# A change to a kernel

A Trainium2 kernel in raw Bass. Each change is traced through the code before it is run; then its result is given, and at the end why.

## The inputs

From the reference program:

~~~python
D_MODEL = 1024
BATCH = 1
SEQ = 1024
DEPTH = 1
DEC_BATCH = 1
DEC_SEQ = 1024
PAST_LEN = 128
MIX_W = D_MODEL
POOL_W = MIX_W // 2
N_POOL = 4
POOL_GROUP = POOL_W // N_POOL
POOL_WINDOWS = (2, 4, 8, 16)
HEAD_DIM = 64
N_HEADS = (MIX_W - POOL_W) // HEAD_DIM
N_KV = 2
GROUP = N_HEADS // N_KV
Q_W = N_HEADS * HEAD_DIM
KV_W = N_KV * HEAD_DIM
IN_W = POOL_W + Q_W + 2 * KV_W
AX_DIM = HEAD_DIM // 2
ROPE_THETA = 10000.0
GRID_W = 64
Q_BLOCK = 128
D_FF = ((8 * D_MODEL // 3 + 255) // 256) * 256
PLE_DIM = 256
EPS = 1e-6
kernel_name = "hybrid_pool_gqa_axial_encoder"
_drawn_inputs = setup_inputs
def setup_inputs(seed: int = 0) -> dict:
    key = jax.random.key(seed)
    ks = jax.random.split(key, 24)
    f32 = jnp.float32
    def nrm(k, shape, scale):
        return jax.random.normal(k, shape, f32) * scale
    def gain(k, shape):
        return 1.0 + 0.05 * jax.random.normal(k, shape, f32)
    return {
        "x_prompt": nrm(ks[0], (BATCH, SEQ, D_MODEL), 1.0),
        "x_sample": nrm(ks[1], (DEC_BATCH, DEC_SEQ, D_MODEL), 1.0),
        "p_prompt": nrm(ks[2], (DEPTH, BATCH, SEQ, PLE_DIM), 1.0),
        "p_sample": nrm(ks[3], (DEPTH, DEC_BATCH, DEC_SEQ, PLE_DIM), 1.0),
        "ln_mix_pre": gain(ks[4], (DEPTH, D_MODEL)),
        "ln_mix_post": gain(ks[5], (DEPTH, D_MODEL)),
        "w_in": nrm(ks[6], (DEPTH, D_MODEL, IN_W), D_MODEL ** -0.5),
        "pool_w": nrm(ks[7], (DEPTH, N_POOL, POOL_GROUP, POOL_GROUP), POOL_GROUP ** -0.5),
        "pool_scale": gain(ks[8], (DEPTH, POOL_W)),
        "q_norm": gain(ks[9], (DEPTH, HEAD_DIM)),
        "k_norm": gain(ks[10], (DEPTH, HEAD_DIM)),
        "w_out": nrm(ks[11], (DEPTH, MIX_W, D_MODEL), MIX_W ** -0.5),
        "ln_ffn_pre": gain(ks[12], (DEPTH, D_MODEL)),
        "ln_ffn_post": gain(ks[13], (DEPTH, D_MODEL)),
        "w_gate": nrm(ks[14], (DEPTH, D_MODEL, D_FF), D_MODEL ** -0.5),
        "w_up": nrm(ks[15], (DEPTH, D_MODEL, D_FF), D_MODEL ** -0.5),
        "w_down": nrm(ks[16], (DEPTH, D_FF, D_MODEL), D_FF ** -0.5),
        "w_ple_proj": nrm(ks[17], (DEPTH, PLE_DIM, D_MODEL), PLE_DIM ** -0.5),
        "w_ple_gate": nrm(ks[18], (DEPTH, D_MODEL, D_MODEL), D_MODEL ** -0.5),
        "b_ple_gate": nrm(ks[19], (DEPTH, D_MODEL), 0.02),
    }
def setup_inputs(seed=0):
    import zlib
    import numpy as np
    out = dict(_drawn_inputs(seed))
    spreads = {}
    factors = {'q_norm': 8.0, 'k_norm': 8.0, 'b_ple_gate': 29.053}
    for name, (base, spread) in spreads.items():
        noise = np.random.default_rng([zlib.crc32(name.encode()), seed]).standard_normal(out[name].shape)
        drawn = base * np.exp(spread * noise) if base else spread * noise
        out[name] = __import__('jax').numpy.asarray(drawn.astype(out[name].dtype))
    for name, factor in factors.items():
        out[name] = (out[name] * factor).astype(out[name].dtype)
    return out
~~~

## The kernel

This version passes the check below. Parts that the changes do not touch are left out, as marked.

~~~python
import itertools
from collections import namedtuple
from contextlib import ExitStack
import numpy as np
import concourse.bass as bass
from concourse import mybir
F32 = mybir.dt.float32
F32R = mybir.dt.float32r
BF16 = mybir.dt.bfloat16
ALU = mybir.AluOpType
ACT = mybir.ActivationFunctionType
AX = mybir.AxisListType
P = 128
D = 1024
SEQ = 1024
NSEQ = 2
KT = D // P
NT = SEQ // P
# ... lines 19 to 34 left out
CH = 512
NCH = NSEQ * SEQ // CH
NP = 7
# ... lines 38 to 42 left out
NJ = DFF // P // 2
DPART = ((2, 3, 3, 3), (3, 3, 3, 2))
# ... lines 45 to 52 left out
        for part in range(len(DPART[s])):
# ... lines 54 to 56 left out
UNITS = ffn_units()
NU = len(UNITS)
NST = NU * NP
LASTP = len(DPART[0]) - 1
FIRST_OF = {u.fill: u.n for u in reversed(UNITS)}
NG = NJ
# ... lines 63 to 77 left out
USES = []
for _f in (0, 5):
    USES += [("piece", 0)] * (NP * len(fill_pieces(_f)))
    if _f == 5:
        POST_SQ = len(USES)
# ... lines 83 to 85 left out
PLE_USE = len(USES)
USES += [("piece", 0)] * (2 + KT)
PIECES = tuple(itertools.accumulate([0] + [kind == "piece" for kind, _ in USES]))
FILL_PIECE = {0: 0, 5: NP * len(fill_pieces(0))}
FILL_SLOTS = 6
def fill_landed(f, q):
    slot = q % FILL_SLOTS
# ... lines 93 to 95 left out
HI_USES = 5
def hi_landed(slot, uses):
    return 16 * len(range(slot, uses, 3))
# ... lines 99 to 107 left out
def misc_schedule():
# ... lines 109 to 113 left out
    return {k: n for n, k in enumerate(order)}
# ... lines 115 to 117 left out
def encoder_layer(nc, x, xt, p, ident_d, cos_d, sin_d, edge_d, g_mix_pre, g_mix_post, w_in, pool_w,
                  pool_scale, q_norm, k_norm, w_out, g_ffn_pre, g_ffn_post, w_gate, w_up, w_down,
                  w_proj, w_pgate, b_pgate, y):
    x1t_d = nc.dram_tensor("x1_turned", (NCH, P, KT, CH), F32, kind="Internal").ap()
    h2f_d = nc.dram_tensor("h2_forms", (NSEQ, P, NP, KG, CH), F32, kind="Internal").ap()
    fff_d = nc.dram_tensor("ff_forms", (NSEQ, P, NP, NJ, 2, CH), F32, kind="Internal").ap()
    f_d = nc.dram_tensor("f_turned", (NSEQ, P, KT, SEQ), F32, kind="Internal").ap()
    c_d = nc.dram_tensor("mix_turned", (NSEQ, P, KT, SEQ), F32, kind="Internal").ap()
    u_d = nc.dram_tensor("pool_turned", (P, NPOOL, SEQ), F32, kind="Internal").ap()
# ... lines 127 to 132 stand in the diff
        def sem(name):
            return top.enter_context(nc.semaphore(name))
        def sb(stack, name, shape, dt=F32):
            return stack.enter_context(nc.sbuf_tensor(name, shape, dt))
        ps = top.enter_context(nc.psum_tensor("ps", [P, 8, 512], F32))
# ... lines 138 to 147 left out
        waited = {e: sem(f"waited_{n}") for n, e in enumerate(
            (nc.sync, nc.gpsimd, nc.tensor, nc.scalar, nc.vector))}
        def alone(e):
            e.sem_inc(waited[e], 1)
# ... lines 152 to 257 left out
        acc = sb(s_acc, "acc", [P, 8, 2, CH])
# ... lines 259 to 268 left out
        graw = sb(s_ple, "graw", [P, 2, KT * P])
        x2o_1 = sb(s_ple, "x2o_1", [P, 2, SEQ], F32R)
        s_xw = ExitStack()
        xw = sb(s_xw, "xw", [P, 3, SEQ])
# ... lines 273 to 291 left out
        ev = sb(two, "ev", [P, 3, 2, CH])
        g11 = sb(two, "g11", [P, CH])
        stg = sb(two, "stg", [P, 3, 2 * CH])
# ... lines 295 to 300 left out
        S = {n: sem(n) for n in (
# ... lines 302 to 315 left out
            "xr_in0", "xr_in1", "g_hi", "g_split", "gate_done",
            "prod_done", "y_ready", "y_st0", "y_st1",
            "x2_hi", "x2_split", "x2_free", "xb_in0", "xb_in1", "sq_done0", "fx_done",
            "fold_in", "fold_hi", "fold_split", "fold_done", "fold_out", "fold_st",
            "pads_set", "u_st0", "u_st1", "q_st0", "q_st1")}
        later = {**{f"op_in{i}": (f"strip_in{i}", 32) for i in range(NP)}, "fhi_out0": ("strip_in7", 32),
# ... lines 322 to 330 left out
                 "p_in": ("fold_st", 16 * NPOOL),
                 "fb_in": ("fold_in", 16 * NPOOL),
                 "pp_hi": ("fold_hi", NPOOL),
# ... lines 334 to 339 stand in the diff
                 **{f"pl_out{b}": (f"xa_in{b}", 16 * NT) for b in range(2)}}
        def on(name):
            return S[later[name][0]]
        def at_least(name, n):
            return on(name), later[name][1] + n
# ... lines 345 to 357 left out
                    raw_block(u, 0, 1), sum_block(u, 1), raw_block(u, 1, 1))[i]
        def half_landed(u, m):
            h = 2 * u.n + m
# ... lines 361 to 366 stand in the diff
            if s:
                return (x2o_0, x2o_1, x2e)[k][:, e]
            return x2f[:, k, e] if k < 3 else (x2h, x2l)[e][:, k - 3]
        def fill_slot(q):
            slot = q % FILL_SLOTS
            return stg[:, slot] if slot < 3 else fhi[:, slot - 3].rearrange("p x n -> p (x n)").bitcast(F32)
# ... lines 373 to 382 left out
        def ctraw(n):
            return stg[:, n % 2] if n > 1 else wraw[:, 0, n * D:(n + 1) * D]
        block = top.enter_context(nc.Block())
        @block.sync
        def _(sp):
            def const(dst, src):
                sp.dma_start(dst, src).then_inc(consts_in, 16)
# ... lines 390 to 418 left out
            def second_out(n):
                t, b = n - NT, n % 2
                sp.wait_ge(S["u_stored"], n + 1)
# ... lines 422 to 451 left out
            def scales_through(hc):
                sp.wait_ge(*at_least("scales_made", hc + 1))
                sp.dma_start(r_d[hc], recip[:, hc % 2]).then_inc(on("scales_out"), 16)
            def scales_in(hc):
                sp.wait_ge(*at_least("scales_out", 16 * (hc + 1)))
                sp.wait_ge(*at_least("o_scaled", hc))
                sp.dma_start(scales[own_rows(hc)], r_d[hc].rearrange("p t -> (p t)").partition_broadcast(HD))\
                    .then_inc(on("scales_in"), 16)
            def cross(hc):
                sp.wait_ge(S["o_out"], hc + 1)
                sp.wait_ge(S["o_added"], hc)
                sp.dma_start(crossed[own_rows(hc)], ot[other_rows(hc)]).then_inc(on("crossed_in"), 16)
            def attended_out(hc):
                h, half = divmod(hc, 2)
                sp.wait_ge(*at_least("o_scaled", hc + 1))
                sp.dma_start(c_d[h // NH, own_rows(hc), KG + h % NH // 2, half * 512:(half + 1) * 512],
                             atb[own_rows(hc), half]).then_inc(on(f"at_out{half}"), 16)
            def pooled_out(job):
                s, (k, half) = job // NH, divmod(job % NH, 2)
                sp.wait_ge(S["m_ready"], job + 1)
                sp.dma_start(c_d[s, :, k, half * 512:(half + 1) * 512], plb[:, half]).then_inc(on(f"pl_out{half}"), 16)
# ... lines 473 to 553 left out
            def stage_in(use, src):
                kind, n = USES[max(use - 3, POST_SQ - 1)]
                if kind == "piece":
                    sp.wait_ge(S["stg_free"], PIECES[max(use - 2, POST_SQ)])
                else:
                    sp.wait_ge(S["x2_out"], 16 * (n + 1))
                dst = stg[:, use % 3, 0:src.shape[1] * src.shape[2]]
                sp.dma_start(dst.rearrange("p (k n) -> p k n", n=src.shape[2]), src)\
                    .then_inc(S[f"stg_in{use % 3}"], 16)
            def fill_in(f, i):
                s, part = divmod(f, 5)
                if part:
                    k0, nk = DPART0[s][part - 1], DPART[s][part - 1]
                    sp.wait_ge(S["step_done"], NP * (FIRST_OF[f] - 1) + i + 1)
                    sp.dma_start(reg[:, 0:nk, i].rearrange("p k e n -> p k (e n)").bitcast(F32),
                                 fff_d[s, :, FORM[i], k0:k0 + nk].rearrange("p k e n -> p k (e n)"))\
                        .then_inc(on(f"op_in{i}"), 16)
# ... lines 571 to 573 left out
            def piece_in(f, q):
                i, n = divmod(q, len(fill_pieces(f)))
                k, size = fill_pieces(f)[n]
                if q >= FILL_SLOTS:
                    sp.wait_ge(S["stg_free"], FILL_PIECE[f] + q - FILL_SLOTS + 1)
                elif f and q < 3:
                    sp.wait_ge(S["stg_free"], FILL_PIECE[f])
                elif f:
                    sp.wait_ge(*at_least(f"fhi_out{q - 3}", hi_landed(q - 3, HI_USES * NG)))
                    sp.wait_ge(S["f_lo"], 4 * NG)
                elif q in (3, 4):
                    sp.wait_ge(S["mix_done"], 2 * (NSEQ * NT - 1))
                sp.dma_start(fill_slot(q).rearrange("p (k n) -> p k n", n=CH), h2f_d[f // 5, :, FORM[i], k:k + size, :])\
                    .then_inc(on(f"fs_in{q % FILL_SLOTS}"), 16)
            def forms_landed(f):
                s, part = divmod(f, 5)
                pairs = DPART0[s][part - 1] + DPART[s][part - 1]
                for k in (1, 2):
                    sp.wait_ge(S[f"ev_out{k}"], 16 * EV_OUT[k][FIRST_OF[5 * s] + pairs])
                sp.wait_ge(S["g11_out"], 16 * (NG * s + pairs))
                for k in range(3):
                    sp.wait_ge(*at_least(f"fhi_out{k}", hi_landed(k, HI_USES * (NG * s + pairs))))
            def ff_rows(u, at, forms, e):
                return fff_d[u.seq, :, at:at + forms, u.j, e, :]
            def hi_out(u, r):
                n = NG * u.seq + u.j
                slot = (HI_USES * n + r) % 3
# ... lines 601 to 605 left out
                src = fhi[:, slot] if forms == 2 else fhi[:, slot, 0:1]
                sp.dma_start(ff_rows(u, at, forms, e), src.bitcast(F32)).then_inc(on(f"fhi_out{slot}"), 16)
            def lo_out(u, r):
                n = NG * u.seq + u.j
                sp.wait_ge(S["f_lo"], 4 * n + r + 1)
                if r == 0:
                    sp.dma_start(ff_rows(u, 0, 1, 1), g11[:].unsqueeze(1)).then_inc(S["g11_out"], 16)
                else:
                    sp.dma_start(ff_rows(u, (0, 3, 1)[r], 2, 1), ev[:, r]).then_inc(S[f"ev_out{r}"], 16)
# ... lines 615 to 624 stand in the diff
                n = m % KT
                return w_pgate[:, n * P:(n + 1) * P].rearrange("(k p) n -> p k n", p=P)
# ... lines 627 to 633 stand in the diff
                else:
                    sp.wait_ge(S["g_split"], m - 1)
                sp.dma_start(graw[:, m % 2].rearrange("p (k n) -> p k n", n=P), gate_tile(m))\
                    .then_inc(S[f"ple_in{m % 2}"], 16)
            def proj_in(m):
                n = m % KT
                if m < 2:
                    sp.wait_ge(S["g11_out"], 16 * NG * NSEQ)
                else:
                    sp.wait_ge(*at_least("ps_split", m - 1))
                sp.dma_start(praw[:, m % 2].rearrange("p (k n) -> p k n", n=P),
                             w_proj[:, n * P:(n + 1) * P].rearrange("(k p) n -> p k n", p=P))\
                    .then_inc(on(f"pr_in{m % 2}"), 16)
            def tokens_in(s):
                if s:
                    sp.wait_ge(*at_least("pp_split", 1))
                else:
                    sp.wait_ge(S["w_split"], NST)
# ... lines 652 to 659 stand in the diff
                    if n == 0:
                        for k in range(3):
                            sp.wait_ge(S[f"ev_out{k}"], 16 * EV_OUT[k][FIRST_OF[5]])
                    stage_in(POST_SQ + n, f_d[0, :, n, :].rearrange("p (t n) -> p t n", t=2))
                if 6 <= u.j <= 9:
# ... lines 665 to 668 left out
                    if i in (2, 5):
                        sp.wait_ge(S["x2_sum"], n + 1)
                        sp.dma_start(x2_d[0, :, n, :], stg[:, (POST_X2 + 2 * n) % 3, :]).then_inc(S["x2_out"], 16)
# ... lines 672 to 723 left out
            for u in UNITS:
                for i in range(NP):
                    if u.n and i == 0:
# ... lines 727 to 732 left out
                        elif before.part == LASTP:
                            f_out(before, 0, "c_end", 0, 1)
                    if u.n and i == 1:
# ... lines 736 to 739 left out
                        elif before.part == LASTP:
                            f_out(before, 2, "d_end", KG, 0)
                    if u.down and u.part == LASTP and i == 5:
                        f_out(u, 1, "d_sum", KG, 1)
                    if u.down and u.part == LASTP and i == 6:
                        f_out(u, 2, "a_end", 0, 0)
                    if i == 1 and u.n + 1 < NU:
                        weights_in(UNITS[u.n + 1], 1)
                    if i == 5 and u.n + 2 < NU:
# ... lines 749 to 764 stand in the diff
                        tokens_in(0)
                    for f, n in FIRST_OF.items():
                        m = NP * u.n + i + (6 if f % 5 else 7) - NP * n
# ... lines 768 to 773 left out
            f_out(u, 2, "d_end", KG, 0)
            def residual_in(n):
                if n >= 2:
                    sp.wait_ge(S["y_ready"], n - 1)
                else:
                    sp.wait_ge(S["step_done"], NST)
                sp.dma_start(xr[:, n % 2], x2_d[0, :, n, :]).then_inc(S[f"xr_in{n % 2}"], 16)
# ... lines 781 to 800 left out
            for k in range(3):
                sp.wait_ge(S[f"ev_out{k}"], 16 * EV_OUT[k][NU])
            sp.wait_ge(S["d_end"], NU)
            sp.dma_start(fb[:], f_d[1]).then_inc(on("fb_in"), 16)
# ... lines 805 to 1037 left out
        def _(pe):
# ... lines 1039 to 1215 left out
            def product(u, i, between=None):
                st, chain = NP * u.n + i, CHAIN[i]
                pe.wait_ge(S["w_split"], st + 1)
                if FIRST_OF[u.fill] == u.n:
                    if u.down:
                        pe.wait_ge(*at_least(f"op_in{i}", 16 * (4 * u.seq + u.part + 1)))
                    else:
                        pe.wait_ge(S["op_split"], NP * u.seq + i + 1)
                pe.wait_ge(S[("a_end", "b_sum", "c_end", "d_end", "a_mid", "c_mid", "d_sum")[i]],
# ... lines 1225 to 1234 left out
                last.then_inc(S["step_done"], 1)
# ... lines 1236 to 1271 left out
            def embed_tile(m):
                pe.wait_ge(*at_least("pp_split", m // KT + 1))
                pe.wait_ge(*at_least("ps_split", m + 1))
                if m < 2:
                    pe.wait_ge(S[("c_end", "d_end")[m]], NU)
# ... lines 1277 to 1280 left out
                for k in range(2):
                    for t in range(2):
                        for r, (a, e) in enumerate(((0, 0), (0, 1), (1, 0))):
                            last = mm(ps[:, 4 + 2 * (m % 2) + t, :], psp[:, m % 2, a, k * P:(k + 1) * P],
                                      pturn[:, k, e, t * CH:(t + 1) * CH], k == 0 and r == 0,
                                      k == 1 and r == 2)
                last.then_inc(on("proj_done"), 1)
            pe.wait_ge(S["a_end"], NU)
# ... lines 1289 to 1295 stand in the diff
            for m in range(2, 2 * KT - 1):
                if m == KT:
                    embed_tile(KT - 1)
                pe.wait_ge(S["g_split"], m + 1)
                pe.wait_ge(*at_least("sig_done", m - 1))
                for k in range(KT):
                    if m == KT:
                        pe.wait_ge(S["x2_split"], KT + k + 1)
# ... lines 1304 to 1311 left out
            pe.wait_ge(S["g_split"], 2 * KT)
# ... lines 1313 to 1320 left out
        def _(act):
            copy = lambda out, src, **k: nc.scalar.activation(out, src, ACT.Copy, **k)
# ... lines 1323 to 1332 left out
            def turned_hi(n):
                act.wait_ge(S[f"xa_in{n % 2}"], (n // 2 + 1) * 16)
                if n >= 2:
                    act.wait_ge(S["q_done"], n - 1)
                    act.wait_ge(S["u_done"], n - 1)
                copy(ht[:, n % 2, 0], xt_a[:, n % 2]).then_inc(S["ht_hi"], 1)
            def strip(k):
                act.wait_ge(S[f"strip_in{k}"], 16)
                copy(win[:, 0, k, :], strip_place(k), scale=gin[:, k:k + 1]).then_inc(S["strip_hi"], 1)
            def token(n):
                return small[:, 2 + n % 2:3 + n % 2]
            def kv_rows(n):
                b = (4, 0)[n % 2]
                act.wait_ge(S["kv_done"], n + 1)
                act.wait_ge(S["x_recip"], n + 1)
                copy(values[:, n, :, 0, :], ps[:, b, KV_W:2 * KV_W].rearrange("p (k d) -> p k d", k=NKV),
                     scale=token(n)).then_inc(S["v_hi"], 1)
                act.wait_ge(S["k_stack"], n)
                copy(ktok[:].rearrange("p k d -> p (k d)"), ps[:, b, 0:KV_W], scale=token(n))\
                    .then_inc(S["k_raw"], 1)
# ... lines 1353 to 1355 left out
            def u_rows(n):
                act.wait_ge(S["u_done"], n + 1)
                act.wait_ge(S["u_turned"], n)
                copy(utok[:], ps[:, (2, 1)[n % 2], :], scale=token(n)).then_inc(S["u_out"], 1)
            def q_rows(n):
                act.wait_ge(S["q_done"], n + 1)
                act.wait_ge(S["x_recip"], n + 1)
                act.wait_ge(S["q_rope"], n)
                copy(qtok[:].rearrange("p h d -> p (h d)"), ps[:, (3, 7)[n % 2], :], scale=token(n))\
                    .then_inc(S["q_out"], 1)
# ... lines 1366 to 1369 left out
            def turned_rows(n):
# ... lines 1371 to 1373 left out
                act.wait_ge(S["u_turned"], n + 1)
# ... lines 1375 to 1378 left out
                copy(out, ps[:, 5, :].rearrange("p (g n) -> p g n", g=NPOOL)).then_inc(S["u_stored"], 1)
# ... lines 1380 to 1382 left out
            def fold_hi(g):
                act.wait_ge(S["fold_in"], 16 * (g + 1))
                act.wait_ge(S["fold_done"], g)
                copy(fold_hl[:, 0], fold_raw[:]).then_inc(S["fold_hi"], 1)
            def fold_back(g):
                act.wait_ge(S["fold_done"], g + 1)
                act.wait_ge(S["fold_st"], 16 * g)
                copy(fold_out[:], pair(5)).then_inc(S["fold_out"], 1)
# ... lines 1391 to 1395 left out
            copy(win[:, 0, 0, kv], strips[:, 0, kv], scale=gin[:, 0:1]).then_inc(S["early_hi"], 1)
            act.wait_ge(S["strip_in0"], 16)
            copy(win[:, 0, 0, rest], strips[:, 0, rest], scale=gin[:, 0:1]).then_inc(S["strip_hi"], 1)
# ... lines 1399 to 1444 left out
            def q_out(h, half):
# ... lines 1446 to 1458 left out
            def concat_hi(n):
# ... lines 1460 to 1462 left out
                copy(ct[n % 2][:, 0].rearrange("p k n -> p (k n)"), ctraw(n)).then_inc(S["c_hi"], 1)
# ... lines 1464 to 1501 left out
            def x1_out(n):
# ... lines 1503 to 1505 left out
                copy(x1t[:].rearrange("p k n -> p (k n)"), pair(5)).then_inc(S["x1_out"], 1)
            for k in range(3, KT):
                out_strip(k)
            def weights_hi(st):
# ... lines 1510 to 1514 left out
                if st >= 3:
                    act.wait_ge(S["step_done"], st - 2)
                copy(ring_block(u, st, 0), weight_source(u, i)).then_inc(S["w_hi"], 1)
            def fill_hi(f, i):
                u = UNITS[FIRST_OF[f]]
                if f:
                    act.wait_ge(S["step_done"], NP * (u.n - 1) + i + 1)
# ... lines 1522 to 1530 left out
                for n, (k, size) in enumerate(fill_pieces(f)):
                    q = i * len(fill_pieces(f)) + n
                    act.wait_ge(*at_least(f"fs_in{q % FILL_SLOTS}", fill_landed(f, q)))
                    if f == 5 and k == 2:
                        act.wait_ge(S[("d_sum", "a_end", "c_end", "d_end")[i % 4]], u.n - (1 if i < 4 else 0))
                    copy(reg[:, k:k + size, i, 0, :],
                         fill_slot(q).rearrange("p (k n) -> p k n", n=CH)).then_inc(S["op_hi"], 1)
            def silu(u, which):
                n = NG * u.seq + u.j
                if which == 0:
                    act.wait_ge(S["step_done"], NP * u.n + 5)
# ... lines 1542 to 1544 left out
                    out, src = g11[:], ps[:, 0, :]
                else:
                    act.wait_ge(S[("d_sum", "c_end", "d_end")[which - 1]], u.n + 1)
                    out = src = ev[:, (1, 2, 0)[which - 1], 0]
                nc.scalar.activation(out, src, ACT.Silu).then_inc(S["silu"], 1)
            def ff_hi(u, r):
                n = NG * u.seq + u.j
                use = HI_USES * n + r
                slot = use % 3
                act.wait_ge(*at_least(f"fhi_out{slot}", hi_landed(slot, use)))
                if use >= 3 and (use - 3) % HI_USES < 4:
                    act.wait_ge(S["f_lo"], 4 * ((use - 3) // HI_USES) + (use - 3) % HI_USES + 1)
                if r == 0:
                    act.wait_ge(S["ff_done"], 4 * n + 1)
                    copy(fhi[:, slot, 0], g11[:]).then_inc(S["f_hi"], 1)
                    return
                act.wait_ge(S["t_done"], 4 * n + (3, 3, 4)[r - 1])
                copy(fhi[:, slot].rearrange("p x n -> p (x n)"), ev[:, (1, 2, 0)[r - 1]].rearrange("p x n -> p (x n)"))\
                    .then_inc(S["f_hi"], 1)
            def middle(u):
                act.wait_ge(S["step_done"], NP * u.n + 1)
                act.wait_ge(S["d_end"], u.n)
                act.wait_ge(S["ev_out0"], 16 * EV_OUT[0][u.n])
                act.wait_ge(S["f_lo"], 4 * (NG * (u.seq + 1) if u.down else NG * u.seq + u.j))
                act.wait_ge(S["acc_sum"], POOL_ADDS[u.n])
# ... lines 1570 to 1577 stand in the diff
                    act.wait_ge(S["gate_done"], m - 1)
                    act.wait_ge(S[f"ple_in{m % 2}"], 16 * (m // 2))
# ... lines 1580 to 1589 stand in the diff
                    act.wait_ge(S[f"stg_in{use % 3}"], staged(use))
                    nc.scalar.activation(stg[:, use % 3, :], stg[:, use % 3, :], ACT.Square).then_inc(S["f_sq"], 1)
                if u.j == 5 and i == 0:
                    act.wait_ge(S["sum_done"], 2)
# ... lines 1594 to 1616 left out
            for st in range(NST + 1):
                u, i = UNITS[min(max(st, 0) // NP, NU - 1)], st % NP
                inside = 0 <= st < NST
# ... lines 1620 to 1632 left out
                if inside and u.n and i == 1 and not UNITS[u.n - 1].down:
                    ff_hi(UNITS[u.n - 1], 3)
                if inside and not u.down and i == 5:
                    silu(u, 0)
                    silu(u, 1)
                if inside and not u.down and i == 6:
                    ff_hi(u, 0)
                    silu(u, 2)
                if inside and u.down and u.part == 0 and i == 5:
                    act.wait_ge(S["step_done"], NP * u.n + 5)
                    copy(acc[:, acc_at(u, 1)].rearrange("p x n -> p (x n)"), pair(0)).then_inc(S["a_end"], 1)
                if inside and not u.down and u.seq == 1:
                    norm_step(u, i)
                for f in (0, 5):
# ... lines 1647 to 1658 stand in the diff
                if m >= 2:
                    act.wait_ge(*at_least("proj_done", m - 1))
                act.wait_ge(*at_least(f"pr_in{m % 2}", 16 * (m // 2 + 1)))
                copy(psp[:, m % 2, 0], praw[:, m % 2]).then_inc(on("ps_hi"), 1)
            def tokens_hi(s):
# ... lines 1664 to 1666 left out
                else:
                    act.wait_ge(S["step_done"], NST)
                for k in range(2):
                    last = copy(pturn[:, k, 0], praw_t[:, k])
                last.then_inc(on("pp_hi"), 1)
            def second_hi(k):
# ... lines 1673 to 1675 left out
                copy(x2_half(1, k, 0), fb[:, k]).then_inc(S["x2_hi"], 1)
            proj_hi(0)
            tokens_hi(0)
            for m in range(2 * KT):
# ... lines 1680 to 1690 left out
                if m == 2 * KT - 1:
                    for t in range(2):
                        act.wait_ge(S["gate_done"], m + t + 1)
                        nc.scalar.activation(sig[:, m % 2, t * CH:(t + 1) * CH], ps[:, 2 * (m % 2) + t, :],
                                             ACT.Sigmoid, bias=bgate[:, n:n + 1]).then_inc(on("sig_done"), 1)
                    break
                act.wait_ge(S["gate_done"], m + 1)
                nc.scalar.activation(sig[:, m % 2], pair(2 * (m % 2)), ACT.Sigmoid,
                                     bias=bgate[:, n:n + 1]).then_inc(on("sig_done"), 1)
                if m + 2 < 2 * KT:
                    tile_hi(m + 2)
                if m + 1 < 2 * KT:
# ... lines 1703 to 1709 stand in the diff
                        nc.scalar.activation(sqb[:], fb[:, k], ACT.Square).then_inc(S["f_sq"], 1)
                if m == KT - 2:
                    for k in range(3):
                        second_hi(k)
        @block.vector
        def _(dve):
# ... lines 1716 to 1724 left out
            def head_sums(src, h, done):
                a = tmp_a[:, 0:h, :]
                go(V.tensor_tensor(a, src, src, ALU.mult))
                V.tensor_reduce(small[:, 6:6 + h], a, AX.X, ALU.add).then_inc(done, 1)
# ... lines 1729 to 1744 left out
            def turned_lo(n):
                s = n % 2
                dve.wait_ge(S["ht_hi"], n + 1)
                V.tensor_tensor(ht[:, s, 1], xt_a[:, s], f(ht[:, s, 0]), ALU.subtract).then_inc(S["ht_split"], 1)
            def strip(k):
                dve.wait_ge(S["strip_hi"], k + 1)
                V.scalar_tensor_tensor(out=win[:, 1, k, :], in0=strip_place(k),
                                       scalar=gin[:, k:k + 1], in1=f(win[:, 0, k, :]),
                                       op0=ALU.mult, op1=ALU.subtract).then_inc(S["strip_split"], 1)
            def v_lo(n):
                dve.wait_ge(S["k_raw"], n + 1)
                V.scalar_tensor_tensor(
                    out=values[:, n, :, 1, :], in0=ps[:, (4, 0)[n % 2], KV_W:2 * KV_W].rearrange("p (k d) -> p k d", k=NKV),
                    scalar=small[:, 2 + n % 2:3 + n % 2], in1=f(values[:, n, :, 0, :]),
                    op0=ALU.mult, op1=ALU.subtract).then_inc(S["v_split"], 1)
            def k_rows(n, ropes):
# ... lines 1761 to 1766 left out
                V.tensor_tensor(kstack[:, :, 2:4, :], wide, kstack[:, :, 0:2, :], ALU.subtract)\
                    .then_inc(S["k_stack"], 1)
            def q_sum(n):
                dve.wait_ge(S["q_out"], n + 1)
# ... lines 1771 to 1840 left out
            for s in range(NSTEP):
# ... lines 1842 to 1844 left out
                for half in range(2):
# ... lines 1846 to 1848 left out
                    V.tensor_tensor(pt[at][:, 1], ps[:, 4 + half, :].rearrange("p (k n) -> p k n", k=4),
                                    f(pt[at][:, 0]), ALU.subtract).then_inc(S["p_split"], 1)
# ... lines 1851 to 1887 left out
            def weights_lo(st):
                u, i = UNITS[st // NP], st % NP
                dve.wait_ge(S["w_hi"], st + 1)
                V.tensor_tensor(ring_block(u, st, 1), weight_source(u, i), f(ring_block(u, st, 0)),
                                ALU.subtract).then_inc(S["w_split"], 1)
            def fill_lo(fill, i, part=slice(None)):
                pieces = fill_pieces(fill)
                for n, (k, size) in tuple(enumerate(pieces))[part]:
# ... lines 1896 to 1899 left out
                    dve.sem_inc(S["stg_free"], 1)
                if n == len(pieces) - 1:
                    dve.sem_inc(S["op_split"], 1)
            flat = lambda ap: ap.rearrange("p x n -> p (x n)")
            def g_tile(u):
                dve.wait_ge(S["a_mid"], u.n + 1)
                dve.wait_ge(S["step_done"], NP * u.n + 2)
                V.tensor_tensor(flat(ev[:, 0]), flat(ev[:, 0]), pair(2), ALU.add).then_inc(S["b_sum"], 1)
            def c22_middle(u):
                dve.wait_ge(S["step_done"], NP * u.n + 3)
# ... lines 1910 to 1918 left out
                if not u.down or u.part == LASTP:
                    dve.wait_ge(S["ev_out1"], 16 * EV_OUT[1][u.n])
                    dve.wait_ge(S["t_done"], 4 * NG * (u.seq + 1) if u.down else 4 * (NG * u.seq + u.j))
                V.tensor_tensor(flat(out), flat(base), pair(4), ALU.add).then_inc(S["c_mid"], 1)
            def c22_end(u):
                dve.wait_ge(S["step_done"], NP * u.n + 4)
# ... lines 1925 to 1927 left out
            def c11_end(u):
                dve.wait_ge(S["step_done"], NP * u.n + 5)
# ... lines 1930 to 1936 left out
            def c12_end(u):
                dve.wait_ge(S["step_done"], NP * u.n + 6)
                if not u.down:
                    base, out = ev[:, 0], ev[:, 2]
                    dve.wait_ge(S["ev_out2"], 16 * EV_OUT[2][u.n])
                elif u.part == 0:
                    base, out = ev[:, 0], acc[:, acc_at(u, 2)]
                else:
                    base = out = acc[:, acc_at(u, 2)]
                    dve.wait_ge(S["acc_sum"], POOL_ADDS[u.n] + 2)
                    if u.part == LASTP:
                        dve.wait_ge(S["acc_sum"], POOL_ADDS[u.n] + 3)
                        out = ev[:, 0]
                V.tensor_tensor(flat(out), flat(base), pair(4), ALU.add).then_inc(S["c_end"], 1)
            def c21_end(u):
                dve.wait_ge(S["step_done"], NP * u.n + 7)
                dve.wait_ge(S["c_end"], u.n + 1)
                if not u.down:
                    base = out = ev[:, 0]
                elif u.part == 0:
                    base, out = ev[:, 0], acc[:, acc_at(u, 3)]
# ... lines 1958 to 1964 stand in the diff
            def gated(u, which):
                n = NG * u.seq + u.j
                dve.wait_ge(S["silu"], 4 * n + which + 1)
                if which == 0:
                    V.tensor_tensor(g11[:], g11[:], ps[:, 1, :], ALU.mult).then_inc(S["ff_done"], 1)
                    dve.wait_ge(S["ff_done"], 4 * n + 1)
                    dve.sem_inc(S["a_end"], 1)
                else:
                    t = ev[:, (1, 2, 0)[which - 1]]
                    V.tensor_tensor(t[:, 0], t[:, 0], t[:, 1], ALU.mult).then_inc(S["ff_done"], 1)
            def ff_lo(u, r):
                n = NG * u.seq + u.j
                slot = (HI_USES * n + r) % 3
                dve.wait_ge(S["f_hi"], 4 * n + r + 1)
                if r == 0:
                    dve.wait_ge(S["t_done"], 4 * n + 2)
                    V.tensor_tensor(g11[:].bitcast(F32R), g11[:], f(fhi[:, slot, 0]), ALU.subtract)\
                        .then_inc(S["f_lo"], 1)
                    return
                src = flat(ev[:, (1, 2, 0)[r - 1]])
                dve.wait_ge(S["t_done"], 4 * n + (3, 4, 4)[r - 1])
                out = src.bitcast(F32R)
                if r == 3:
                    use = HI_USES * n + 4
                    dve.wait_ge(*at_least(f"fhi_out{use % 3}", hi_landed(use % 3, use)))
                    dve.wait_ge(S["f_lo"], 4 * n + 2)
                    out = flat(fhi[:, use % 3])
                V.tensor_tensor(out, src, f(flat(fhi[:, slot])), ALU.subtract).then_inc(S["f_lo"], 1)
            def sum_halves(t, out):
                go(V.tensor_copy(out[:, 0], sumsq[:, t * CH:(t + 1) * CH]))
                V.tensor_tensor(out[:, 1], sumsq[:, t * CH:(t + 1) * CH], f(out[:, 0]), ALU.subtract)\
# ... lines 1996 to 2013 stand in the diff
                    if n < KT:
                        use = POST_SQ + n
                        dve.wait_ge(S["f_sq"], n + 1)
                        if n == 0:
                            go(V.tensor_copy(sumsq[:], stg[:, use % 3, :]))
                        else:
                            go(V.tensor_tensor(sumsq[:], sumsq[:], stg[:, use % 3, :], ALU.add))
                        dve.sem_inc(S["stg_free"], 1)
# ... lines 2022 to 2029 left out
                if 6 <= u.j <= 9 and i in (1, 4):
                    n = 2 * (u.j - 6) + (i == 4)
                    use = POST_X2 + 2 * n
                    dve.wait_ge(S[f"stg_in{use % 3}"], staged(use))
# ... lines 2034 to 2061 left out
            for st in range(NST + 1):
                u, i = UNITS[min(max(st, 0) // NP, NU - 1)], st % NP
                inside = 0 <= st < NST
# ... lines 2065 to 2079 left out
                if 2 <= st < NST - 2 and not (i == 2 and u.down and u.seq == 0 and u.part == 0 and u.q == 0):
# ... lines 2081 to 2085 left out
                if inside and u.n and i == 1 and not UNITS[u.n - 1].down:
                    ff_lo(UNITS[u.n - 1], 2)
                    ff_lo(UNITS[u.n - 1], 3)
                if inside and not u.down and i == 5:
                    gated(u, 0)
                    gated(u, 1)
                if inside and not u.down and i == 6:
                    gated(u, 2)
                if inside and not u.down and u.seq == 1:
                    norm_step(u, i)
                for fill in (0, 5):
# ... lines 2097 to 2108 stand in the diff
                    .then_inc(on("ps_split"), 1)
            def tokens_lo(s):
                dve.wait_ge(*at_least("pp_hi", s + 1))
                for k in range(2):
                    last = V.tensor_tensor(pturn[:, k, 1], praw_t[:, k], f(pturn[:, k, 0]), ALU.subtract)
                last.then_inc(on("pp_split"), 1)
            def second_lo(k):
                dve.wait_ge(S["x2_hi"], KT + k + 1)
                V.tensor_tensor(x2_half(1, k, 1), fb[:, k], f(x2_half(1, k, 0)), ALU.subtract)\
                    .then_inc(S["x2_split"], 1)
            def y_sum(m):
# ... lines 2120 to 2127 left out
                else:
                    dve.wait_ge(S[f"ev_out{m % 2}"], 16 * EV_OUT[m % 2][NU])
# ... lines 2130 to 2221 left out
~~~

## The check

Each version is built for the chip and then run in the instruction-level simulator with its race detector on. The run must end, and the outputs must be finite and agree with the reference within bounds. A version can fail by a data race, a semaphore race, a deadlock, NaN or inf, wrong values, a read of memory that it has not written, or a refusal by the build. The simulator fills memory that was never written with NaN and refuses most reads of bytes that still belong to an earlier tile. The race detector takes semaphore waits and drains, with what follows from them, as order. Queue order serves between TensorE's matmuls and transposes, except in the row-tile case below; on another engine it does not order a compute instruction's write after an earlier compute instruction's read, whatever the distance. It also counts as data races, when nothing orders them, two engines on one PSUM bank and 32-partition quadrant, reads included; two matmuls from different row tiles of one tiling mode into one bank and quadrant; and two Pool instructions in which different Q7 cores both read or both write the same 16 partitions, the cores being counted from each operand's start partition. A wait on an engine's compute instruction covers its earlier compute instructions. Most reads of SBUF or PSUM bytes last written under another tensor's name are refused, padding included.

## Change 1, to the kernel above

~~~diff
--- before.py
+++ after.py
@@ -127,6 +127,7 @@
     q_d = nc.dram_tensor("query_rows", (NT, P, NH * HD), F32, kind="Internal").ap()
     wf_d = nc.dram_tensor("out_folded", (NPOOL, P, D), F32, kind="Internal").ap()
     r_d = nc.dram_tensor("row_scales", (2 * NSEQ * NH, P, 4), F32, kind="Internal").ap()
+    xs_d2 = nc.dram_tensor("x2_split_rows", (P, KT, 2, SEQ), F32, kind="Internal").ap()
     x2_d = nc.dram_tensor("x2_turned", (NSEQ, P, KT, SEQ), F32, kind="Internal").ap()
     top = ExitStack()
     with top:
@@ -334,6 +335,9 @@
                  "pp_split": ("fold_split", NPOOL),
                  "proj_done": ("fold_done", NPOOL),
                  "sig_done": ("fold_out", NPOOL),
+                 **{f"rows_st{b}": (("kv_done", "u_done", "q_done")[b], NSEQ * NT) for b in range(3)},
+                 **{f"row_back{k}": (name, NSEQ * NT) for k, name in enumerate(
+                     ("v_hi", "k_raw", "v_split", "u_out", "q_out", "u_turned", "u_stored", "k_stack"))},
                  "chan_in": ("pw_raw", 32), "q_back": ("first_in", 32),
                  **{f"ct_in{b}": (f"u_st{b}", 8 * NT) for b in range(2)},
                  **{f"at_out{b}": (f"q_st{b}", 8 * NT) for b in range(2)},
@@ -361,6 +365,8 @@
             return S[f"raw_w{h % 3}"], sum(16 * (2 if UNITS[v // 2].down else 4) for v in range(h % 3, h + 1, 3))
         def acc_at(u, block):
             return 4 * u.q + block
+        def rows_stored(k):
+            return 32 * len(range(k % 3, k + 1, 3))
         def x2_half(s, k, e):
             if s and k >= 3:
                 return x2_half(0, k - 3, e)
@@ -615,10 +621,10 @@
             def ahead_in(n, src):
                 use = PLE_USE + n
                 if n < 3:
-                    sp.wait_ge(*at_least(f"fhi_out{n}", hi_landed(n, HI_USES * NG * NSEQ)))
+                    sp.wait_ge(*at_least(f"fhi_out{use % 3}", hi_landed(use % 3, HI_USES * NG * NSEQ)))
                     sp.wait_ge(S["f_lo"], 4 * NG * NSEQ)
                 else:
-                    sp.wait_ge(S["stg_free"], PIECES[use - 2])
+                    sp.wait_ge(*at_least(f"rows_st{use % 3}", rows_stored(n - 3)))
                 dst = xw[:, use % 3].rearrange("p (k n) -> p k n", n=src.shape[2])
                 sp.dma_start(dst, src).then_inc(S[f"stg_in{use % 3}"], 16)
             def gate_tile(m):
@@ -627,7 +633,17 @@
             def x2_row_in(k):
                 if k == 0:
                     sp.wait_ge(S["x2_out"], 16 * KT)
-                ahead_in(2 + k, x2_d[0, :, k, :].rearrange("p (t n) -> p t n", t=2))
+                ahead_in(k, x2_d[0, :, k, :].rearrange("p (t n) -> p t n", t=2))
+            def x2_halves_out(k):
+                slot = (PLE_USE + k) % 3
+                sp.wait_ge(S["x2_split"], k + 1)
+                sp.dma_start(xs_d2[:, k, 0], stg[:, slot]).then_inc(on(f"rows_st{slot}"), 16)
+                sp.dma_start(xs_d2[:, k, 1], xw[:, slot]).then_inc(on(f"rows_st{slot}"), 16)
+            def x2_halves_in(k):
+                sp.wait_ge(*at_least(f"rows_st{(PLE_USE + k) % 3}", rows_stored(k)))
+                sp.wait_ge(S["step_done"], NP * (NU - 2) if k < 3 else NP * (NU - 1) + k - 2)
+                for e in range(2):
+                    sp.dma_start(x2_half(0, k, e).bitcast(F32), xs_d2[:, k, e]).then_inc(on(f"row_back{k}"), 16)
             def gate_in(m):
                 if m < 4:
                     sp.wait_ge(S["w_split"], NP * (NU - 1))
@@ -652,8 +668,9 @@
                 sp.dma_start(praw_t[:], p[s].rearrange("(k p) n -> p k n", p=P)).then_inc(on("p_in"), 16)
             def f_out(u, tile, done, row, half):
                 sp.wait_ge(S[done], u.n + 1)
+                src = acc[:, acc_at(u, 3)] if u.seq and done == "d_end" else ev[:, tile]
                 sp.dma_start(f_d[u.seq, :, row + 2 * u.q:row + 2 * u.q + 2, half * CH:(half + 1) * CH],
-                             ev[:, tile]).then_inc(S[f"ev_out{tile}"], 16)
+                             src).then_inc(S[f"ev_out{tile}"], 16)
             def norm_in(u, i):
                 if 1 <= u.j <= 3 and i in (0, 2, 4) and 3 * (u.j - 1) + i // 2 < KT:
                     n = 3 * (u.j - 1) + i // 2
@@ -749,16 +766,19 @@
                         weights_in(UNITS[u.n + 2], 0)
                     if not u.down and u.seq == 1:
                         norm_in(u, i)
-                    if u.n == NU - 6 and i in (2, 4):
-                        ahead_in(i // 2 - 1, gate_tile(i // 2 - 1))
-                    if u.n == NU - 3 and i >= 4:
-                        x2_row_in(i - 4)
-                    if u.n == NU - 2 and i in (3, 4, 5):
-                        x2_row_in(i)
+                    early = NP * (u.n - (NU - 8)) + i
+                    if early >= 0 and early % 4 == 0 and early // 4 < KT:
+                        x2_row_in(early // 4)
+                    if early >= 5 and early % 4 == 1 and early // 4 - 1 < KT:
+                        x2_halves_out(early // 4 - 1)
+                    if u.n == NU - 3 and i in (2, 4):
+                        ahead_in(KT + i // 2 - 1, gate_tile(i // 2 - 1))
+                    if u.n == NU - 2 and i in (1, 3, 5):
+                        x2_halves_in(i // 2)
+                    if u.n == NU - 1 and i >= 2:
+                        x2_halves_in(i + 1)
                     if u.n == NU - 1 and i in (2, 3):
                         gate_in(i)
-                    if u.n == NU - 1 and i in (3, 4):
-                        x2_row_in(i + 3)
                     if u.n == NU - 1 and i == 6:
                         proj_in(0)
                         proj_in(1)
@@ -1289,7 +1309,7 @@
             pe.wait_ge(S["b_sum"], NU)
             pe.wait_ge(S["g_split"], 2)
             for k in range(KT):
-                pe.wait_ge(S["x2_split"], k + 1)
+                pe.wait_ge(*at_least(f"row_back{k}", 32))
                 for m in range(2):
                     gate_row(m, k)
             embed_tile(0)
@@ -1570,8 +1590,9 @@
                 copy(ev[:, 0].rearrange("p x n -> p (x n)"), pair(0)).then_inc(S["a_mid"], 1)
             def tile_hi(m):
                 if m < 2:
-                    use = PLE_USE + m
-                    act.wait_ge(S["x2_out"], 16 * KT)
+                    use = PLE_USE + KT + m
+                    for k in range(KT - 3, KT):
+                        act.wait_ge(*at_least(f"rows_st{(PLE_USE + k) % 3}", rows_stored(k)))
                     act.wait_ge(S[f"stg_in{use % 3}"], staged(use))
                     src = xw[:, use % 3]
                 else:
@@ -1580,10 +1601,10 @@
                     src = graw[:, m % 2]
                 copy(gsp[:, m % 2, 0], src).then_inc(S["g_hi"], 1)
             def row_hi(k):
-                use = PLE_USE + 2 + k
-                act.wait_ge(S["step_done"], NP * (NU - 2) if k < 3 else NP * (NU - 1) + k - 2)
+                use = PLE_USE + k
+                act.wait_ge(S["x2_out"], 16 * KT)
                 act.wait_ge(S[f"stg_in{use % 3}"], staged(use))
-                copy(x2_half(0, k, 0), xw[:, use % 3]).then_inc(S["x2_hi"], 1)
+                copy(stg[:, use % 3].bitcast(F32R), xw[:, use % 3]).then_inc(S["x2_hi"], 1)
             def norm_step(u, i):
                 if 1 <= u.j <= 3 and i in (1, 3, 5) and 3 * (u.j - 1) + i // 2 < KT:
                     use = POST_SQ + 3 * (u.j - 1) + i // 2
@@ -1647,12 +1668,11 @@
                     m = st + (4 if f else 2) - NP * FIRST_OF[f]
                     if (0 if f else 4) <= m < NP:
                         fill_hi(f, m)
-                if inside and u.n == NU - 6 and i in (4, 6):
+                early = NP * (u.n - (NU - 8)) + i
+                if inside and early >= 0 and early % 4 == 3 and early // 4 < KT:
+                    row_hi(early // 4)
+                if inside and u.n == NU - 3 and i in (4, 6):
                     tile_hi(i // 2 - 2)
-                if inside and u.n == NU - 2 and i in (1, 3, 5):
-                    row_hi(i // 2)
-                if inside and u.n == NU - 1 and i >= 2:
-                    row_hi(i + 1)
             def proj_hi(m):
                 if m == 0:
                     act.wait_ge(S["ev_out2"], 16 * EV_OUT[2][NU])
@@ -1703,7 +1723,7 @@
                     proj_hi(m + 1)
                 if m in (1, 2):
                     act.wait_ge(*at_least("fb_in", 16))
-                    act.wait_ge(S["x2_split"], KT)
+                    act.wait_ge(S["g_split"], 2)
                     for k in range(4 * m - 4, 4 * m):
                         if k:
                             act.wait_ge(S["sq_done0"], k)
@@ -1958,7 +1978,7 @@
                 else:
                     base = out = acc[:, acc_at(u, 3)]
                     dve.wait_ge(S["acc_sum"], POOL_ADDS[u.n] + 3)
-                    if u.part == LASTP:
+                    if u.part == LASTP and u.seq == 0:
                         out = ev[:, 2]
                         dve.wait_ge(S["ev_out2"], 16 * (EV_OUT[2][u.n] + 1))
                 V.tensor_tensor(flat(out), flat(base), pair(6), ALU.add).then_inc(S["d_end"], 1)
@@ -1996,18 +2016,13 @@
                     .then_inc(S["sum_split"], 1)
             def tile_lo(m):
                 dve.wait_ge(S["g_hi"], m + 1)
-                src = xw[:, (PLE_USE + m) % 3] if m < 2 else graw[:, m % 2]
+                src = xw[:, (PLE_USE + KT + m) % 3] if m < 2 else graw[:, m % 2]
                 V.tensor_tensor(gsp[:, m % 2, 1], src, f(gsp[:, m % 2, 0]), ALU.subtract).then_inc(S["g_split"], 1)
-                if m < 2:
-                    dve.wait_ge(S["g_split"], m + 1)
-                    dve.sem_inc(S["stg_free"], 1)
             def row_lo(k):
-                use = PLE_USE + 2 + k
+                slot = (PLE_USE + k) % 3
                 dve.wait_ge(S["x2_hi"], k + 1)
-                V.tensor_tensor(x2_half(0, k, 1), xw[:, use % 3], f(x2_half(0, k, 0)), ALU.subtract)\
+                V.tensor_tensor(xw[:, slot].bitcast(F32R), xw[:, slot], stg[:, slot], ALU.subtract)\
                     .then_inc(S["x2_split"], 1)
-                dve.wait_ge(S["x2_split"], k + 1)
-                dve.sem_inc(S["stg_free"], 1)
             def norm_step(u, i):
                 if 1 <= u.j <= 4 and (u.j, i) != (1, 0) and i in (0, 2, 4):
                     n = 3 * (u.j - 1) + i // 2 - 1
@@ -2097,12 +2112,11 @@
                     m = st + (4 if fill else 2) - NP * FIRST_OF[fill]
                     if (0 if fill else 4) <= m < NP:
                         fill_lo(fill, m)
-                if inside and u.n == NU - 6 and i in (4, 6):
+                early = NP * (u.n - (NU - 8)) + i
+                if inside and early >= 0 and early % 4 == 3 and early // 4 < KT:
+                    row_lo(early // 4)
+                if inside and u.n == NU - 3 and i in (4, 6):
                     tile_lo(i // 2 - 2)
-                if inside and u.n == NU - 2 and i in (1, 3, 5):
-                    row_lo(i // 2)
-                if inside and u.n == NU - 1 and i >= 2:
-                    row_lo(i + 1)
             def proj_lo(m):
                 dve.wait_ge(*at_least("ps_hi", m + 1))
                 V.tensor_tensor(psp[:, m % 2, 1], praw[:, m % 2], f(psp[:, m % 2, 0]), ALU.subtract)\
~~~

### Trace

1. Hunks in order.
 - New DRAM `xs_d2` (P, KT, 2, SEQ), F32.
 - `later` gains `rows_st0..2` on kv_done/u_done/q_done and `row_back0..7` on v_hi … k_stack, all offset NSEQ*NT = 16.
 - `rows_stored(k)` is 32 per row of a slot.
 - `ahead_in`: the first three waits name `fhi_out{use % 3}`; later ones wait `rows_st`, not `stg_free`.
 - `x2_row_in(k)` becomes use `PLE_USE + k`; `x2_halves_out` and `x2_halves_in` are new.
 - `f_out` reads acc for seq 1 d_end.
 - The SP schedule starts rows at unit NU-8; gate tiles move to NU-3.
 - PE waits `row_back{k}` 32.
 - ACT `tile_hi`, `row_hi` and the sqb wait change.
 - DVE `c21_end`, `tile_lo`, `row_lo` change, and the `stg_free` increments go.
 - ACT and DVE schedules move.

2. Unit numbers. D_FF = 2816, so NJ = 11 = NG. `acc_at` is `4 * u.q + block` in 8 slots, so q is 0 or 1. Each sequence has 11 + 4*2 = 19 units and NU = 38. NU-8 = 30 is the first down unit of seq 1; unit 29 is the last gate/up unit (n = 21).

3. New semaphores. Do the offsets match? kv, u and q rows run per token tile with n up to 15, as `second_out` with `t = n - NT` shows for u, so 16 fits. Rows 0, 3, 6 share one semaphore: 32, 64, 96, and each pair of stores follows an `ahead_in` that waited for the earlier pair. `row_back{k}` gets two DMAs, 32, and the PE waits for 32. Other aliases in the omitted part of `later` cannot be seen.

4. xw and stg reuse. Row k: load at early 4k, ACT/DVE at 4k+3, store at 4k+5. `row_hi(0)` writes stg after `x2_out` 128, so the x2 stores from stg have landed. `row_hi(3)` waits `stg_in`, whose load followed `rows_st` 32, covering both halves of row 0. Last: row 7 loads at 28, splits at 31, stores at 33. Gates use n = 8, 9, behind rows 5 and 6. `staged` stays consecutive over ten uses.

5. `row_lo` writes `xw[:, slot].bitcast(F32R)` in place from xw and stg. These are fp32-sized SBUF operands, the same form as `g11[:].bitcast(F32R)`. The store waits `x2_split`, which follows ACT through `x2_hi`. Legal and ordered.

6. Return loads. k = 0..2 at unit 36 with step_done 252; k = 3..7 at unit 37, i = 2..6, with 260..264. These are the counts ACT waited for before. PE reads each row after the full 32. `xs_d2` is written before it is read, guarded by `rows_st`.

7. acc as output source. For units 36 and 37 d_end lands in acc[3] and acc[7]. `f_out` waits d_end, and the shape [P, 2, CH] equals ev's. The dropped `ev_out2` wait protected ev[:, 2], no longer written there. The fb load still waits the whole ev_out totals. For sqb, `g_split` 2 covers the last xw reads by DVE; ACT's `tile_hi` waits cover the stores.

8. Removed `stg_free` increments: the remaining printed waits on it are for fill 5 and stage_in, all earlier than PLE_USE. Nothing starves.

9. The first trip of the new schedule. At unit 30, i = 0, early = 0, SP runs `x2_row_in(0)`, then `ahead_in(0, ...)`. It waits `hi_landed(slot, HI_USES * NG * NSEQ)` = every fhi store of uses 0..109 in that slot, and `f_lo` 88. Unit 29 owns uses 105..109: slot 0 has 105 and 108, slot 1 has 106 and 109, slot 2 has 107. Are these stores issued by SP before this point?

10. Who produces them: ACT runs `ff_hi(UNITS[u.n - 1], 3)` (use 108) at unit 30, i = 1. DVE runs `ff_lo(..., 2)` and `ff_lo(..., 3)` (the latter writing use 109) at unit 30, i = 1. These two engines can go on while SP stands, since unit 30's first weights were asked for in units 28 and 29. So `f_lo` 88 alone can be met.

11. Who stores them: `hi_out`, on the same SP queue. The calls are in the omitted bodies of `if u.n and i == 0:` and `if u.n and i == 1:`. Each has `elif before.part == LASTP`, so each has a branch for a gate/up unit before it. For the down case c_end's tile leaves at i = 0 and d_end's at i = 1. r = 3 is the d tile, and use 109 is its low half, so the matching place is i = 1. The visible SP schedule after those blocks has no `hi_out`.

12. Which slot? Fill pieces of two rows from four give 14 uses per fill, POST_SQ = 28. Eight squares and two uses per x2 row (`POST_X2 + 2 * n`) give PLE_USE = 52, slot 1 (the defining lines are partly omitted). The edit from `n` to `use % 3` agrees with a nonzero remainder. Slot 1 needs use 109.

13. Then SP at unit 30, i = 0 waits for a store it would itself issue at i = 1. The earlier version made this wait at unit 32, i = 4, behind those calls. While SP stands, `fill_in` for m = 6 of fill 6 (printed after the early block) is not issued either, so the PE stops at unit 30's last product, and every engine follows.

14. Weighing. Reuse of xw, stg, acc and the return loads closes in the printed lines. The fault likely to be met first is the wait at early = 0 ahead of SP's own last fhi stores. It rests on the placement of two omitted calls, strongly suggested by the d_end pattern and the engines' i = 1 steps. If those calls stand at i = 0, the version would pass. The forecast is a hang.

Verdict before the run: it deadlocks (chance of passing: 39 in 100).

### Result

The version deadlocked.

~~~text
DeadlockException: Deadlock detected!
simulate(): machine quiescent with 7 timeline(s) still parked — deadlock:
  Core 0: SP waits for an instruction of its own.
  Core 0: SP is stuck at I-1642 (EventSemaphore, just before kernel.py:629): x1_stored (Sem181) is 832 and must be >= 848. SP I-1651 (DMACopy, kernel.py:613) would add 16, but comes 5 instructions after this wait, on the same engine.
  Core 0: PE is stuck at I-14716 (EventSemaphore, just before kernel.py:1249): w_split (Sem191) is 216 and must be >= 217. DVE I-24181 (TensorTensor, kernel.py:1911) would add 1, but comes 3 instructions after I-24176, where DVE is stuck; 49 more instructions would add to it.
  Core 0: DVE is stuck at I-24176 (TensorTensor, kernel.py:2024): x2_hi (Sem235) is 0 and must be >= 1. ACT I-20108 (Activation, kernel.py:1342) would add 1, but ACT is stuck at it; 15 more instructions would add to it.
  Core 0: PL is stuck at I-3748 (EventSemaphore, just before kernel.py:967): raw_w0 (Sem187) is 1152 and must be >= 1184. SP I-1653 (DMACopy, kernel.py:551) would add 16, but comes 6 instructions after I-1642, where SP is stuck; 9 more instructions would add to it.
  Core 0: ACT is stuck at I-20108 (Activation, kernel.py:1342): stg_in1 (Sem196) is 128 and must be >= 144. SP I-1643 (DMACopy, kernel.py:629) would add 16, but comes 1 instruction after I-1642, where SP is stuck; 3 more instructions would add to it.
~~~

## Trying a fix

Step 13 found this. `I-1642` is the `fhi_out1` wait in `ahead_in`, on `x1_stored` through a likely alias: 832 against 848. The missing 16 is SP's `I-1651`, likely `hi_out` at unit 30, `i == 1`. Moving the schedule two steps puts row 0 behind it and keeps all distances.

~~~diff
--- before.py
+++ after.py
@@ -767,5 +767,5 @@
                     if not u.down and u.seq == 1:
                         norm_in(u, i)
-                    early = NP * (u.n - (NU - 8)) + i
+                    early = NP * (u.n - (NU - 8)) + i - 2
                     if early >= 0 and early % 4 == 0 and early // 4 < KT:
                         x2_row_in(early // 4)
@@ -1669,5 +1669,5 @@
                     if (0 if f else 4) <= m < NP:
                         fill_hi(f, m)
-                early = NP * (u.n - (NU - 8)) + i
+                early = NP * (u.n - (NU - 8)) + i - 2
                 if inside and early >= 0 and early % 4 == 3 and early // 4 < KT:
                     row_hi(early // 4)
@@ -2113,5 +2113,5 @@
                     if (0 if fill else 4) <= m < NP:
                         fill_lo(fill, m)
-                early = NP * (u.n - (NU - 8)) + i
+                early = NP * (u.n - (NU - 8)) + i - 2
                 if inside and early >= 0 and early % 4 == 3 and early // 4 < KT:
                     row_lo(early // 4)
~~~

Row 0 now loads at unit 30, `i` = 2, after SP's `i == 1` blocks. Row 7 is split at unit 34, `i` = 5, and stored at unit 35, `i` = 0, still before the gate loads at `i` = 2 and 4 and the return loads at unit 36. No count changes. The remaining risk is a race over shared bytes of `xw`, `stg` or `acc`, whose omitted layout the hang may have hidden. Chance of passing: 70 in 100.

The patched version passed the check.

The patched version passed; it was not run on a chip. The patch cures the fault: SP issues its last fhi stores before the wait for them. "keeps all distances" is false: only those among row load, split and store stay, while row 7's store moves two steps nearer the gate loads. It gives up two steps of the earlier start. The alias and the place of `hi_out` were guesses at left-out lines.

## Why change 1 failed

The wait in `ahead_in` asks for every fhi store of its slot. For slot 1 that is uses 1, 4, ..., 109: 37 stores, 592. The missing store is use 109, unit 29's last. Before the change, the same wait stood behind `u.n == NU - 6 and i in (2, 4)`, after those stores.

A chip would hang as well (not run): the sequencer reads its instructions in turn, and the Trainium skill's page "Debugging Trainium Hangs" names an unsatisfiable set of semaphore waits among the usual causes of a hang.

The trace in hindsight. Steps 9 to 13 decided it. The place of the `hi_out` call was inferred from left-out bodies, and slot 1 from partly omitted lines. I-1651 shows that the store stands behind the wait, `stg_in1` at 128 against 144 supports slot 1, and the patched version's pass agrees with both.

Step 8 is false: "the remaining printed waits on it are for fill 5 and stage_in". `piece_in` also waits on `stg_free` for fill 0 when `q >= FILL_SLOTS`; that is harmless.

Step 13 is false in its link "is not issued either, so the PE stops": the message has PE on `w_split` 217, held by DVE in `row_lo(0)`. `product` tests `w_split` before `op_in`. The place, unit 30's last product, is right.

To carry over. When a change moves a DMA issue earlier on a queue, check that each increment its waits need from that same queue comes from instructions standing before it there, counting to the last store of the slot.
